# A change to a kernel

A Trainium2 kernel in Tile. Each change is traced through the code before it is run; then its result is given, and at the end why.

## The inputs

From the reference program:

~~~python
D_MODEL = 2048
BATCH = 1
SEQ = 256
DEPTH = 1
GRID_W = 64
CTX_LEN = 256
MIX_WIDTH = D_MODEL
POOL_WIDTH = MIX_WIDTH // 2
POOL_WINDOWS = (2, 4, 8, 16)
N_POOL_GROUPS = len(POOL_WINDOWS)
POOL_GROUP = POOL_WIDTH // N_POOL_GROUPS
MLSTM_WIDTH = MIX_WIDTH - POOL_WIDTH
MLSTM_HEADS = 4
MLSTM_HEAD_DIM = MLSTM_WIDTH // MLSTM_HEADS
CHUNK = 64
QK_CONV = 3
N_GROUPS = 4
EXPERTS_PER_GROUP = 8
N_EXPERTS = N_GROUPS * EXPERTS_PER_GROUP
TOP_K = 2
D_EXPERT = 512
EPS = 1e-6
Q0 = POOL_WIDTH
O0 = Q0 + MLSTM_WIDTH
K0 = O0 + MLSTM_WIDTH
V0 = K0 + MLSTM_WIDTH
G0 = V0 + MLSTM_WIDTH
IN_COLS = G0 + 4 * MLSTM_HEADS
kernel_name = "hymba_pool_mlstm_hmoe_dit_layer"
_drawn_inputs = setup_inputs
def setup_inputs(seed: int = 0) -> dict:
    key = jax.random.key(seed)
    ks = jax.random.split(key, 24)
    nrm = lambda k, s: jax.random.normal(k, s, jnp.float32)
    D = D_MODEL
    fb = jnp.linspace(3.0, 6.0, MLSTM_HEADS)
    zb = jnp.zeros((MLSTM_HEADS,), jnp.float32)
    gate_base = jnp.stack([zb, fb, zb, fb])
    return {
        "x": nrm(ks[0], (BATCH, SEQ, D)),
        "c": nrm(ks[1], (BATCH, D)),
        "ctx": nrm(ks[2], (BATCH, CTX_LEN, D)),
        "c_ctx": nrm(ks[3], (D,)),
        "w_mod": nrm(ks[4], (DEPTH, D, 6 * D)) * (0.5 * D ** -0.5),
        "b_mod": 0.02 * nrm(ks[5], (DEPTH, 6 * D)),
        "norm1_g": 1.0 + 0.02 * nrm(ks[6], (DEPTH, D)),
        "w_in": nrm(ks[7], (DEPTH, D, IN_COLS)) * D ** -0.5,
        "w_conv_q": nrm(ks[8], (DEPTH, QK_CONV, MLSTM_WIDTH)) * QK_CONV ** -0.5,
        "w_conv_k": nrm(ks[9], (DEPTH, QK_CONV, MLSTM_WIDTH)) * QK_CONV ** -0.5,
        "gate_bias": gate_base + 0.1 * nrm(ks[10], (DEPTH, 4, MLSTM_HEADS)),
        "head_norm_g": 1.0 + 0.02 * nrm(ks[11], (DEPTH, MLSTM_WIDTH)),
        "w_pool": nrm(ks[12], (DEPTH, N_POOL_GROUPS, POOL_GROUP, POOL_GROUP)) * POOL_GROUP ** -0.5,
        "pool_scale": 1.0 + 0.02 * nrm(ks[13], (DEPTH, POOL_WIDTH)),
        "w_out": nrm(ks[14], (DEPTH, MIX_WIDTH, D)) * MIX_WIDTH ** -0.5,
        "norm2_g": 1.0 + 0.02 * nrm(ks[15], (DEPTH, D)),
        "w_group": nrm(ks[16], (DEPTH, D, N_GROUPS)) * D ** -0.5,
        "b_group": 0.01 * nrm(ks[17], (DEPTH, N_GROUPS)),
        "w_router": nrm(ks[18], (DEPTH, D, N_EXPERTS)) * D ** -0.5,
        "b_router": 0.01 * nrm(ks[19], (DEPTH, N_EXPERTS)),
        "w1": nrm(ks[20], (DEPTH, N_EXPERTS, D, D_EXPERT)) * D ** -0.5,
        "w3": nrm(ks[21], (DEPTH, N_EXPERTS, D, D_EXPERT)) * D ** -0.5,
        "w2": nrm(ks[22], (DEPTH, N_EXPERTS, D_EXPERT, D)) * D_EXPERT ** -0.5,
        "final_g": 1.0 + 0.02 * nrm(ks[23], (D,)),
    }
def setup_inputs(seed=0):
    import zlib
    import numpy as np
    out = dict(_drawn_inputs(seed))
    spreads = {}
    factors = {'norm1_g': 8.0,
     'head_norm_g': 181.076,
     'pool_scale': 19.667,
     'norm2_g': 13.294,
     'b_group': 33.815,
     'b_router': 31.329,
     'final_g': 25.056,
     'ctx': 3.344,
     'c_ctx': 8.0,
     'w_conv_q': 8.0,
     'w_conv_k': 5.008}
    for name, (base, spread) in spreads.items():
        noise = np.random.default_rng([zlib.crc32(name.encode()), seed]).standard_normal(out[name].shape)
        drawn = base * np.exp(spread * noise) if base else spread * noise
        out[name] = __import__('jax').numpy.asarray(drawn.astype(out[name].dtype))
    for name, factor in factors.items():
        out[name] = (out[name] * factor).astype(out[name].dtype)
    return out
~~~

## The kernel

This version passes the check below. Parts that the changes do not touch are left out, as marked.

~~~python
from contextlib import ExitStack
import numpy as np
import concourse.bass as bass
import concourse.tile as tile
from concourse import mybir
from concourse._compat import with_exitstack
F32 = mybir.dt.float32
F32R = mybir.dt.float32r
I32 = mybir.dt.int32
AF = mybir.ActivationFunctionType
OP = mybir.AluOpType
D = 2048
T = 256
KT = 16
NH = 4
HD = 256
HA = HD + 1
NG = 4
EPG = 8
NE = 32
FF = 512
EPS = 1e-6
GRID = 64
WINDOWS = (2, 4, 8, 16)
Q0, O0, K0, V0, G0 = 1024, 2048, 3072, 4096, 5120
NEG = -1e30
CAP = 32
SLOT = NH * HA * 2
N_SLOTS = 23
LAST_BLOCKS = ((0, 512), (512, 512), (1024, 512), (1536, 256), (1792, 256))
KG = (1, 3, 4, 4, 4)
KG0 = tuple(sum(KG[:n]) for n in range(len(KG)))
LAST = len(KG) - 1
PA_K = {1: 16, 2: 8, 3: 4, 4: 4}
C_ID, C_SEL, C_IOTA, C_TIE, C_ONE = 0, 128, 130, 162, 174
C_MF, C_MB, C_PERM, C_ROW, C_UT = 175, 303, 431, 559, 567
C_A, C_B, C_N = 175, 567, 695
# ... lines 38 to 56 left out
    rows = T // GRID
    p = np.zeros((len(WINDOWS), T, T), np.float64)
    for g, w in enumerate(WINDOWS):
        def box(n):
            m = np.zeros((n, n))
            for t in range(n):
                lo, hi = max(t - w // 2, 0), min(t - w // 2 + w, n)
                m[t, lo:hi] = 1.0 / (hi - lo)
            return m
        p[g] = np.kron(box(rows), box(GRID)) - np.eye(T)
    pm = p.transpose(2, 0, 1).reshape(2, 128, len(WINDOWS), T).transpose(1, 2, 0, 3)
    return a, np.ascontiguousarray(pm.astype(np.float32).reshape(128, -1))
@with_exitstack
def hymba_kernel(ctx: ExitStack, tc: tile.TileContext, x, c, ctx_in, c_ctx, w_mod, b_mod, norm1_g, w_in,
# ... lines 71 to 76 left out
    big = ctx.enter_context(tc.tile_pool(name="big", bufs=N_SLOTS))
    cst = ctx.enter_context(tc.tile_pool(name="cst", bufs=1))
    sml = ctx.enter_context(tc.tile_pool(name="sml", bufs=2))
    psp = ctx.enter_context(tc.tile_pool(name="psp", bufs=8, space=bass.MemoryType.PSUM))
    uid = [0]
    def nm(s):
        uid[0] += 1
        return f"{s}_{uid[0]}"
    def slot(shape, dt=F32, name="s"):
        n = int(np.prod(shape[1:]))
        assert n <= SLOT
        return big.tile(shape, dt, name=nm(name), tag="slot")
    def ps(shape=(128, 512), name="ps"):
        return psp.tile(list(shape), F32, name=nm(name), tag="ps")
    SIZES = {"s2k": (512, 4), "s1k": (264, 3)}
    GROUP = {n: "s2k" for n in ("parts", "ev", "da", "he", "heT", "ye", "w", "gwr", "prm", "rbx", "cb")}
    GROUP.update({n: "s1k" for n in ("fT", "oh", "co", "cT", "ti", "cc", "ut")})
    def small(shape, name, dt=F32, bufs=None):
        tag = GROUP.get(name, name)
        if tag in SIZES:
            bufs = SIZES[tag][1]
        return sml.tile(shape, dt, name=nm(name), tag=tag, **({} if bufs is None else {"bufs": bufs}))
    def dump(name, ap):
        if dbg is not None and name in dbg:
            nc.gpsimd.dma_start(dbg[name], ap)
    act, dve, pe = nc.scalar, nc.vector, nc.tensor
    def mm(out_, lhsT, rhs, start, stop, **kw):
        pe.matmul(out_, lhsT, rhs, start=start, stop=stop, **kw)
    copy_turn = [0]
    def copy(dst, src):
        copy_turn[0] ^= 1
        if copy_turn[0]:
            act.activation(dst, src, AF.Copy)
        else:
            dve.tensor_copy(dst, src)
    def rsqrt(dst, v, w, scale):
        p = v.shape[0]
        a = small([128, 16], "rs_a")[:p, :w]
        b = small([128, 16], "rs_b")[:p, :w]
        dve.tensor_scalar(a, v, scale, EPS, op0=OP.mult, op1=OP.add)
        act.activation(b, a, AF.Sqrt)
        dve.reciprocal(dst, b)
        dve.tensor_tensor(b, dst, dst, op=OP.mult)
        dve.tensor_tensor(b, b, a, op=OP.mult)
        dve.tensor_scalar(b, b, -0.5, 1.5, op0=OP.mult, op1=OP.add)
        dve.tensor_tensor(dst, dst, b, op=OP.mult)
    PRE2 = 3
    SWITCH = 0
    ORDER = (4, 3, 2, 5)
    PRE = 3
    SIDE_STEPS = 54
    SIDE_END = 0.9
    DA_SHARE = (0, 5, 14, 14, 54)
    DA_FROM = (0, 0.05, 0.05, 0.05, 0.05, 0.05)
    DF_LAG = 7
    ON_POOL = (1, 4, 7, 10, 13, 15)
    LO_DVE = 0.6
    TAP_POOL = 0
    ADD_POOL = ()
    IN_COLS = {"k": K0, "v": V0, "q": Q0, "o": O0, "p": 0}
    in_order = {n: "kqkqvovopp" if n < LAST else "kkqqvvoopp" for n in range(LAST + 1)}
    jobs = []
    for n in range(LAST + 1):
        seen = {}
        if n:
            jobs.append(("gates", n))
        for kind in in_order[n]:
# ... lines 144 to 148 left out
    OUT_K = ((0, 4), (8,), (12,))
# ... lines 150 to 152 left out
        for cb in range(4):
# ... lines 154 to 157 left out
    N_GROUPS_OF = {"k": 4, "v": 4, "q": 2, "o": 2, "p": 2}
    def groups(job):
        if job[0] == "in":
            return N_GROUPS_OF[job[2]]
        return {"pool": 16, "out": 2}.get(job[0], 1)
    def weight(job):
        if job[0] in ("gates", "in"):
            return KG[job[1]] / (16 if job[0] == "gates" else 4)
        return 0.33 if job[0] == "pool" else 0.0 if job[0] in ("join", "route") else 1.0
# ... lines 167 to 170 left out
    da = []
# ... lines 172 to 175 left out
    def pa_steps(n):
        r = []
        for ch in range(2):
            r += [("pa", ch, n, kq) for kq in range(KT // PA_K[KG[n]])] + [("pc", ch, n)]
        return r + [("xn", n, jj) for jj in range(KG[n])]
    loaders = [j for j in jobs if j[0] in ("in", "out")]
    after = dict(zip(loaders, loaders[1:]))
    plan = [("xt", 0, 0)] + pa_steps(0) + [("split",) + loaders[0]]
    starts = [0] + [jobs.index(("gates", n)) for n in range(1, LAST + 1)] + [jobs.index(("join",)), len(jobs)]
    for n in range(LAST + 2):
# ... lines 186 to 192 left out
        def spread(ops, f0, f1):
            for i, op in enumerate(ops):
                items.append((t * (f0 + (f1 - f0) * (i + 0.5) / len(ops)), 2, op))
        if n == 0:
            spread([("xt", m, jj) for m in range(1, LAST + 1) for jj in range(KG[m])], 0.0, 0.3)
        if n < LAST:
            spread(pa_steps(n + 1), 0.0, 0.95)
        if n == LAST:
            spread([("side",)] * SIDE_STEPS, 0.02, SIDE_END)
        take = len(da) if n > LAST else min(len(da), DA_SHARE[n])
        if take:
            spread(da[:take], DA_FROM[n], 1.0)
            del da[:take]
        items.sort(key=lambda v: v[:2])
        plan += [v[2] for v in items]
    plan.append(("route", 3, 0))
    plan.insert(plan.index(("in", 0, "v", 1, 0)), ("late",))
    plan.insert(plan.index(("out", 1, 2, 8, 0)), ("wr",))
    plan.insert(plan.index(("route", 1, 0)), ("c0",))
    for op in [o for o in plan if o[0] == "df"] if DF_LAG else ():
        i = at = plan.index(op)
        lag = 0
        while lag < DF_LAG and at + 1 < len(plan) and plan[at + 1] != ("join", 0):
            at += 1
            lag += plan[at][0] in ("in", "pool", "out")
        plan.insert(at, plan.pop(i))
    stream, tiles, index, issued = [], {}, {}, [0]
    def add_load(key, src):
        index[key] = len(stream)
        stream.append((key, src))
    for op in plan:
        if op[0] == "da":
            _, ch, n, kq = op
            add_load(op, w_mod[:, ch * D + n * 512:ch * D + (n + 1) * 512]
                     .rearrange("(p k) f -> p k f", k=KT)[:, 4 * kq:4 * kq + 4, :])
        elif op[0] == "pa":
            _, ch, n, kq = op
            c0, nk = ch * D + 128 * KG0[n], PA_K[KG[n]]
            add_load(op, w_mod[:, c0:c0 + 128 * KG[n]]
                     .rearrange("(p k) f -> p k f", k=KT)[:, nk * kq:nk * kq + nk, :])
        elif op[0] == "split" and op[1] == "in":
            _, _, n, kind, b = op
            c0 = IN_COLS[kind] + 512 * b
            r0 = 128 * KG0[n]
            add_load(op, w_in[r0:r0 + 128 * KG[n], c0:c0 + 512].rearrange("(k p) f -> p k f", p=128))
        elif op[0] == "split":
            _, _, _, cb, k0 = op
            r0 = 128 * k0
            add_load(op, w_out[r0:r0 + 512, cb * 512:cb * 512 + 512].rearrange("(k p) f -> p k f", p=128))
    for g in range(8):
        for jq in range(4):
            for wi, w in ((0, w1), (1, w3)):
                for e in range(4):
                    add_load(("w13", g, jq, wi, e),
                             w[4 * g + e].rearrange("(p k) f -> p k f", k=KT)[:, 4 * jq:4 * jq + 4, :])
        if g == 7:
            for i, (c0, wd) in enumerate(LAST_BLOCKS):
                for e in range(4):
                    add_load(("w2", g, i, e), w2[4 * g + e].rearrange("(p k) d -> p k d", k=4)[:, :, c0:c0 + wd])
            break
        for k in range(4):
            for e in range(4):
                add_load(("w2", g, k, e), w2[4 * g + e].rearrange("(p k) d -> p k d", k=4)[:, k, :]
                         .rearrange("p (b d) -> p b d", d=512))
    pre_now = [PRE]
    def ahead(upto):
        while issued[0] < min(len(stream), upto):
            key, src = stream[issued[0]]
            t = slot(list(src.shape), F32, "raw")
            nc.sync.dma_start(t, src)
            tiles[key] = t
            issued[0] += 1
    def get(key, depth):
        ahead(index[key] + max(depth, 1))
        return tiles.pop(key)
    ca = cst.tile([128, C_A], F32, name="ca")
    scol = cst.tile([128, KT, 32], F32, name="scol")
    gacc = cst.tile([128, 512], F32, name="gacc")
    cc = small([128, KT, 2], "cc")
    prm0 = small([128, 128], "prm")
    nc.scalar.dma_start(cc[:, :, 0], c[0].rearrange("(p k) -> p k", k=KT))
    nc.scalar.dma_start(cc[:, :, 1], c_ctx.rearrange("(p k) -> p k", k=KT))
    xt = []
    for i in range(4):
        t = slot([128, D], name="x")
        nc.sync.dma_start(t, (x if i < 2 else ctx_in)[(i % 2) * 128:(i % 2) * 128 + 128, :])
        if i == 0:
            nc.sync.dma_start(ca, const_a[:, 0:C_A])
# ... lines 281 to 284 left out
    ident = ca[:, C_ID:C_ID + 128]
    one = ca[:, C_ONE:C_ONE + 1]
    ones = one.to_broadcast([128, 128])
    rbx = small([128, 512], "rbx")
    nc.gpsimd.memset(scol, 0.0)
    nc.gpsimd.memset(gacc, 0.0)
    sc1 = cst.tile([128, KT], F32, name="sc1")
    act.activation(scol[:, :, 0:2], cc, AF.Silu)
    dve.tensor_copy(sc1, scol[:, :, 0])
    ssq = cst.tile([128, 2, 4], F32, name="ssq")
    rstd1 = cst.tile([128, 4], F32, name="rstd1")
    scr = cst.tile([128, 2], F32, name="scr")
# ... lines 297 to 305 left out
    rsqrt(rstd1, ssq[:, 0, :], 4, 1.0 / D)
    dg = small([128, 4, 128], "parts")
    for i in range(4):
        dve.tensor_scalar(dg[:, i, :], ident, rstd1[:, i:i + 1], None, op0=OP.mult)
    rb_ps = ps(name="rbx")
    for i in range(4):
        mm(rb_ps[:, 128 * i:128 * i + 128], ones, dg[:, i, :], True, True)
    act.activation(rbx, rb_ps, AF.Copy)
    pcol_ps = ps(name="pcol")
    pe.transpose(pcol_ps[:, 0:48], prm0[0:48], ident[0:48, 0:48])
    pcol0 = cst.tile([128, 48], F32, name="pcol0")
    dve.tensor_copy(pcol0[:, 0:32], pcol_ps[:, 0:32])
    dve.tensor_scalar(pcol0[:, 32:48], pcol_ps[:, 32:48], 1.0, None, op0=OP.add)
    gw = cst.tile([128, KT, 32], F32, name="gw")
    pcol = cst.tile([128, 112], F32, name="pcol")
    gbc = cst.tile([128, 1], F32, name="gbc")
    pj = cst.tile([128, 3, KT], F32, name="pj")
    rb = cst.tile([128, 36], F32, name="rb")
    def do_late():
        nc.gpsimd.dma_start(gw, w_in[:, G0 - 16:].rearrange("(j p) f -> p j f", p=128))
        prm = small([128, 128], "prm")
        nc.gpsimd.dma_start(prm[0:16], norm2_g[0].rearrange("(j p) -> j p", p=128))
        nc.gpsimd.dma_start(prm[16:24], head_norm_g[0].rearrange("(j p) -> j p", p=128))
        nc.gpsimd.dma_start(prm[24:32], pool_scale[0].rearrange("(j p) -> j p", p=128))
        nc.gpsimd.dma_start(prm[32:56], w_conv_q[0].rearrange("t (j p) -> (t j) p", p=128))
        nc.gpsimd.dma_start(prm[56:80], w_conv_k[0].rearrange("t (j p) -> (t j) p", p=128))
        nc.gpsimd.dma_start(prm[80:112], b_mod[0, 3 * D:5 * D].rearrange("(j p) -> j p", p=128))
        p = ps(name="pcol")
        pe.transpose(p[:, 0:112], prm[0:112], ident[0:112, 0:112])
        act.activation(pcol, p[:, 0:112], AF.Copy)
        dve.memset(gbc, 0.0)
        for g, base in enumerate((0, 64, 32, 96)):
            nc.gpsimd.dma_start(gbc[base:base + 4, :], gate_bias[0, g].rearrange("(h o) -> h o", o=1))
        nc.gpsimd.dma_start(pj[:, 0, :], norm2_g[0].rearrange("(p k) -> p k", k=KT))
        nc.gpsimd.dma_start(pj[:, 1:3, :], b_mod[0, 3 * D:5 * D].rearrange("(c p k) -> p c k", p=128, k=KT))
        nc.gpsimd.dma_start(rb[:, 0:4], b_group.to_broadcast([128, 4]))
        nc.gpsimd.dma_start(rb[:, 4:36], b_router.to_broadcast([128, 32]))
    Acol = cst.tile([128, KT, 2], F32, name="Acol")
    Bcol = cst.tile([128, KT, 2], F32, name="Bcol")
    A2 = cst.tile([128, KT], F32, name="A2")
    B2 = cst.tile([128, KT], F32, name="B2")
    A2p = cst.tile([128, KT], F32, name="A2p")
    B2p = cst.tile([128, KT], F32, name="B2p")
    gbc_t, open_ps, open_da = {}, {}, {}
    xT, xh, xl = {}, {}, {}
    RING = 15
    FIRST = 12
    def do_pa(ch, n, kq):
        if kq == 0:
            open_ps[ch] = ps(name="ada")
        acc_ = open_ps[ch]
        w = get(("pa", ch, n, kq), pre_now[0])
        nk, wd = PA_K[KG[n]], 128 * KG[n]
        for i in range(nk):
            k = nk * kq + i
            q = k % 4
            mm(acc_[32 * q:32 * q + 32, 0:wd], scol[:, k, :], w[:, i, :], k < 4, k >= KT - 4)
    def do_pc(ch, n):
        nk = KG[n]
        wd = 128 * nk
        parts = small([128, 512], "parts")
# ... lines 367 to 372 left out
        def col(i):
            return pcol0[:, 16 * i + js.start:16 * i + js.stop, None].to_broadcast([128, nk, 2])
        if ch == 0:
            dve.tensor_tensor(Bcol[:, js, :], ov, col(1), op=OP.add)
        else:
            dve.tensor_tensor(Acol[:, js, :], ov, col(2), op=OP.add)
            dve.tensor_tensor(Acol[:, js, :], Acol[:, js, :], col(0), op=OP.mult)
    def do_xt(n, jj):
        if jj == 0:
            xT[n] = slot([128, KG[n], 512], F32, "xT")
        j = KG0[n] + jj
        p = ps(name="xtp")
        for i in range(4):
            pe.transpose(p[:, 128 * i:128 * i + 128], xt[i][:, 128 * j:128 * j + 128], ident)
        dve.tensor_tensor(xT[n][:, jj, :], p, rbx, op=OP.mult)
        if j == KT - 1:
            xt.clear()
    def do_xn(n, jj):
        if jj == 0:
            xh[n] = slot([128, KG[n], 512], F32R, "xh")
# ... lines 393 to 401 left out
        dve.tensor_tensor(l_, v, h_.bitcast(F32), op=OP.subtract)
    def gate_row(ch):
        if ch not in gbc_t:
            gbc_t[ch] = slot([128, D], name="gb")
            nc.gpsimd.memset(gbc_t[ch], 0.0)
            nc.gpsimd.dma_start(gbc_t[ch][0:1, :], b_mod[0:1, ch * D:(ch + 1) * D])
        return gbc_t[ch]
    def do_da(ch, n, kq):
        w = get(("da", ch, n, kq), pre_now[0])
        if kq == 0:
# ... lines 412 to 414 left out
        if (ch, n) in on_pool:
# ... lines 416 to 423 left out
        for q in range(4):
# ... lines 425 to 427 left out
            else:
                dve.scalar_tensor_tensor(a, w[:, q, :], sc1[:, k:k + 1], a, op0=OP.mult, op1=OP.add)
    def do_df(ch, n):
        a = open_da.pop((ch, n))
        js = slice(4 * n, 4 * n + 4)
        if ch in (3, 4):
# ... lines 434 to 453 left out
    parts_of = {}
    def do_split(key):
        raw = get(("split",) + key, pre_now[0])
        nk = raw.shape[1]
        hi = slot([128, nk, 512], F32R, "hi")
        lo = slot([128, nk, 512], F32R, "lo")
        act.activation(hi, raw, AF.Copy)
        d = 128 * round(4 * nk * LO_DVE)
        l_, r_, h_ = (t.rearrange("p k f -> p (k f)") for t in (lo, raw, hi.bitcast(F32)))
        dve.tensor_tensor(l_[:, 0:d], r_[:, 0:d], h_[:, 0:d], op=OP.subtract)
        nc.gpsimd.tensor_tensor(l_[:, d:], r_[:, d:], h_[:, d:], op=OP.subtract)
        parts_of[key] = (hi, lo)
    def mm3(out_, sh, sl, mh, ml, nk, first=True, last=True):
        for k in range(nk):
            for i, (a, b) in enumerate(((sh, mh), (sh, ml), (sl, mh))):
                mm(out_, a(k), b(k), first and k == 0 and i == 0, last and k == nk - 1 and i == 2)
    acc, done = {}, set()
    def accumulate(n, kind, dst, src, turn):
        if n == 0:
            if turn % 2:
                act.activation(dst, src, AF.Copy)
            else:
                dve.tensor_copy(dst, src)
        elif kind in ADD_POOL:
            t = small([128, 512], "ev")
            act.activation(t, src, AF.Copy)
            nc.gpsimd.tensor_tensor(dst, dst, t, op=OP.add)
        else:
            dve.tensor_tensor(dst, dst, src, op=OP.add)
    def do_in(n, kind, b, gi):
        hi, lo = parts_of["in", n, kind, b]
        p = ps(name="p" + kind)
# ... lines 486 to 492 left out
        else:
            tt = gi
            ts = slice(128 * tt, 128 * tt + 128)
            mm3(p, lambda k: xh[n][:, k, ts], lambda k: xl[n][:, k, ts],
                lambda k: hi[:, k, :], lambda k: lo[:, k, :], KG[n])
            if kind == "v":
                r = tt // 2
# ... lines 500 to 505 left out
                if kind not in acc:
                    acc[kind] = slot([128, 2, 1024], name=kind + "acc")
                accumulate(n, kind, acc[kind][:, tt, 512 * b:512 * b + 512], p, tt)
        if gi == N_GROUPS_OF[kind] - 1:
            parts_of.pop(("in", n, kind, b))
            done.add((n, kind, b))
    def do_gates(n):
        p = ps(name="pg")
        for k in range(KG[n]):
            j = KG0[n] + k
            r = slice(32 * k, 32 * k + 32)
            mm(p[r, :], gw[:, j, :], xT[n][:, k, :], True, True)
        r = slice(0, 32 * KG[n])
        dve.tensor_tensor(gacc[r], gacc[r], p[r, :], op=OP.add)
        del xT[n]
    cat, cat_done = {}, set()
    pool_s = {}
    def do_pool(gi):
        if gi == 0:
            pool_s["m"] = slot([128, NG, 2, 256], name="pm")
            nc.gpsimd.dma_start(pool_s["m"].rearrange("p a b c -> p (a b c)"), const_p)
            pool_s["w"] = slot([128, 8, 256], name="wp")
            nc.gpsimd.dma_start(pool_s["w"], w_pool[0].rearrange("g (k p) f -> p (g k) f", p=128))
            pool_s["d"] = slot([128, 8, 256], name="dT")
        ct = gi % 8
        p = ps(name="pd")
        if gi < 8:
            for st in range(2):
                mm(p[:, 0:256], acc["p"][:, st, 128 * ct:128 * ct + 128], pool_s["m"][:, ct // 2, st, :],
                   st == 0, st == 1)
            copy(pool_s["d"][:, ct, :], p[:, 0:256])
            if gi == 7:
                del acc["p"], pool_s["m"]
        else:
            if gi == 8:
                cat[0] = (slot([128, 8, 256], F32R, "cph"), slot([128, 8, 256], F32R, "cpl"))
            for k in range(2):
                mm(p[:, 0:256], pool_s["w"][:, 2 * (ct // 2) + k, 128 * (ct % 2):128 * (ct % 2) + 128],
                   pool_s["d"][:, 2 * (ct // 2) + k, :], k == 0, k == 1)
            to_cat(0, ct, p[:, 0:256], pcol[:, 24 + ct:25 + ct])
            if gi == 15:
                pool_s.clear()
    def to_cat(half, ct, src, scale):
        hi, lo = cat[half]
        act.activation(hi[:, ct, :], src, AF.Copy, scale=scale)
        dve.scalar_tensor_tensor(lo[:, ct, :], src, scale, hi[:, ct, :].bitcast(F32), op0=OP.mult, op1=OP.subtract)
    hb = {}
    sq = cst.tile([128, 2, 4], F32, name="sq")
    def do_out(part, cb, k0, gi):
        key = "out", part, cb, k0
        if part == 1:
            while 1 not in cat_done and next(side, 0) is None:
                pass
        hi, lo = parts_of[key]
        ch_, cl_ = cat[k0 // 8]
        tt = gi
        first, last = k0 == OUT_K[part][0], k0 == OUT_K[part][-1]
        if first:
            open_ps["out", tt] = ps(name="po")
        p = open_ps["out", tt]
        ts = slice(128 * tt, 128 * tt + 128)
        mm3(p, lambda k: ch_[:, k0 % 8 + k, ts], lambda k: cl_[:, k0 % 8 + k, ts],
            lambda k: hi[:, k, :], lambda k: lo[:, k, :], 4, first, last)
        if gi == 1:
            parts_of.pop(key)
        if last:
            del open_ps["out", tt]
            cs = slice(512 * cb, 512 * cb + 512)
            t = small([128, 512], "ev")
            if tt not in hb:
                hb[tt] = slot([128, D], name="h")
                nc.gpsimd.dma_start(hb[tt], x[128 * tt:128 * tt + 128, :])
            dve.tensor_tensor(t, p, gbc_t[2][:, cs], op=OP.mult)
            if part < 2:
                nc.gpsimd.tensor_tensor(hb[tt][:, cs], hb[tt][:, cs], t, op=OP.add)
            else:
                dve.tensor_tensor(hb[tt][:, cs], hb[tt][:, cs], t, op=OP.add)
                act.activation(t, hb[tt][:, cs], AF.Square, accum_out=sq[:, tt, cb:cb + 1])
    cols = cst.tile([128, 9, 8], F32, name="cols")
    sc = cst.tile([64, 8], F32, name="sc")
    mi = cst.tile([64, 2], F32, name="mi")
    st8 = cst.tile([128, 8, 2], F32, name="st8")
    rs8 = cst.tile([128, 8], F32, name="rs8")
    flo = cols[:, 7:9, :]
    fw, bw = slice(0, 4), slice(32, 36)
    def until(*key):
        while key not in done:
            yield
    def conv(dst, src, wcol):
        s = src.rearrange("p (r t) -> p r t", t=256)
        d = dst.rearrange("p (r t) -> p r t", t=256)
        act.activation(dst, src, AF.Copy, scale=wcol(1))
        dve.scalar_tensor_tensor(d[:, :, 1:], s[:, :, :255], wcol(0), d[:, :, 1:], op0=OP.mult, op1=OP.add)
        if TAP_POOL:
            act.activation(src, src, AF.Copy, scale=wcol(2))
            nc.gpsimd.tensor_tensor(d[:, :, :255], s[:, :, 1:], d[:, :, :255], op=OP.add)
        else:
            dve.scalar_tensor_tensor(d[:, :, :255], s[:, :, 1:], wcol(2), d[:, :, :255], op0=OP.mult, op1=OP.add)
        act.activation(dst, dst, AF.Silu)
    def mlstm():
        rows = slot([128, 2048], name="rows")
        r2 = slot([128, SLOT], name="rows2")
        nc.gpsimd.memset(rows, 0.0)
        nc.gpsimd.memset(r2[0:64, 0:1664], 0.0)
        w_rows = slot([128, 648], F32R, name="wrows")
        nmr, wsel = w_rows[:, 0:256], w_rows[:, 256:648]
        cb = small([128, C_B - C_A], "cb")
        nc.gpsimd.dma_start(cb, const_a[:, C_A:C_B])
        nc.gpsimd.memset(sc, 0.0)
        nc.gpsimd.memset(mi, 0.0)
        act.activation(wsel[:, 0:128], ident, AF.Copy)
        act.activation(wsel[:, 128:384], cb[:, C_MF - C_A:C_MF - C_A + 256], AF.Copy)
        act.activation(wsel[:, 384:392], cb[:, C_ROW - C_A:C_ROW - C_A + 8], AF.Copy)
        gp = ps(name="gp")
        mm(gp, cb[:, C_PERM - C_A:C_PERM - C_A + 128], gacc, True, True)
        G = rows[:, 0:512]
        dve.tensor_scalar(G, gp, gbc, None, op0=OP.add)
        tmp = rows[:, 512:1024]
        fr = slice(64, 128)
        dve.scalar_tensor_tensor(tmp[fr], G[fr], -1.0, G[fr], op0=OP.mult, op1=OP.max)
        act.activation(tmp[fr], tmp[fr], AF.Exp, scale=-1.0)
        act.activation(tmp[fr], tmp[fr], AF.Ln, bias=1.0)
        yield
        LF = rows[0:64, 1024:1536]
        dve.scalar_tensor_tensor(LF, G[fr], 0.0, tmp[fr], op0=OP.min, op1=OP.subtract)
        IG = G[0:64]
        CS = rows[0:64, 1536:1536 + 257]
        zz = rows[0:64, 1800:2048]
        A, R, M, B = (r2[0:64, 256 * i:256 * i + 256] for i in range(4))
        WI, FL, RX = r2[0:64, 1024:1280], r2[0:64, 1280:1536], r2[0:64, 1536:1664]
        def scan(out_, in_, init, kind, rs, rev):
            n = in_.shape[-1]
            o = out_[:, ::-1] if rev else out_
            i = in_[:, ::-1] if rev else in_
            if kind == "add":
                dve.tensor_tensor_scan(o, one[rs].to_broadcast([4, n]), i, init, op0=OP.mult, op1=OP.add)
            else:
                dve.tensor_tensor_scan(o, i, i, init, op0=OP.max, op1=OP.max)
        scan(CS[fw, 0:256], LF[fw, 256:512], 0.0, "add", fw, True)
        scan(CS[bw, 1:257], LF[bw, 256:512], 0.0, "add", bw, False)
        dve.tensor_tensor(A[fw], CS[fw, 1:257], IG[fw, 256:512], op=OP.add)
        dve.tensor_tensor(A[bw], CS[bw, 0:256], IG[bw, 256:512], op=OP.add)
# ... lines 648 to 684 left out
        for i, src in enumerate((A[:, 0:128], A[:, 128:256], R[:, 0:128], R[:, 128:256], RX,
                                 WI[:, 0:128], WI[:, 128:256], FL[:, 0:128])):
# ... lines 687 to 689 left out
        def heads(p, a, b):
            return p[:, 64 * a:64 * b].rearrange("p (a d h) -> p a d h", d=2, h=32)[:, :, :, 0:NH]
# ... lines 692 to 745 left out
                    p = ps(name="pc")
# ... lines 747 to 756 left out
        for h in range(NH):
# ... lines 758 to 837 left out
            for ct in range(2 * h - 2, 2 * h + 2):
                p = ps(name="mt")
                for tt in range(2):
                    pe.transpose(p[:, 128 * tt:128 * tt + 128],
                                 nums[0][:, ct // 2 % 2, 0, tt, 128 * (ct % 2):128 * (ct % 2) + 128], ident)
                to_cat(1, ct, p[:, 0:256], pcol[:, 16 + ct:17 + ct])
            cat_done.add(h)
            yield
        del acc["o"]
    lg, wr_t = [], []
    ut = small([128, 128], "ut")
    rbc = cst.tile([128, 36], F32, name="rbc")
    def do_route(cb):
        wr = wr_t[0]
        for jj in range(0, 4, 2):
            p = ps(name="ht")
            for u in range(2):
                j = 4 * cb + jj + u
                for tt in range(2):
                    pe.transpose(p[:, 256 * u + 128 * tt:256 * u + 128 * tt + 128],
                                 hb[tt][:, 128 * j:128 * j + 128], ident)
            for u in range(2):
                j = 4 * cb + jj + u
                f = small([128, 256], "fT")
                if u:
                    act.activation(f, p[:, 256:512], AF.Copy, scale=A2[:, j:j + 1])
                else:
                    dve.tensor_scalar(f, p[:, 0:256], A2[:, j:j + 1], None, op0=OP.mult)
                for tt in range(2):
                    mm(lg[tt][:, 0:36], f[:, 128 * tt:128 * tt + 128], wr[:, j, :], j == 0, j == KT - 1)
    side = mlstm()
    def do_join():
        for _ in side:
            pass
        wr = wr_t[0]
        nc.gpsimd.dma_start(ut, const_a[:, C_B:C_N])
        lg.extend((ps(name="lg0"), ps(name="lg1")))
        act.activation(scr[:, 1:2], one, AF.Sqrt)
    def do_c0():
        wr = wr_t[0]
        c0 = ps(name="c0")
        for j in range(KT):
            mm(c0[:, 0:36], B2[:, j:j + 1].to_broadcast([128, 128]), wr[:, j, :], j == 0, j == KT - 1)
        dve.tensor_tensor(rbc, c0[:, 0:36], rb, op=OP.add)
    for op in plan:
        kind, a = op[0], op[1:]
        if op == (("pool", 0), ("pool", 8), ("out", 0, 0, 0, 0), ("in", LAST, "p", 0, 0), ("in", LAST, "o", 0, 0))[SWITCH]:
            pre_now[0] = PRE2
        if kind == "side":
            next(side, None)
        elif kind == "split":
            do_split(a)
        elif kind == "gates":
            do_gates(a[0])
        elif kind == "join":
            do_join()
        elif kind == "late":
            do_late()
        elif kind == "c0":
            do_c0()
        elif kind == "wr":
            wr = slot([128, KT, 36], name="wr")
            nc.gpsimd.dma_start(wr[:, :, 0:4], w_group[0].rearrange("(j p) f -> p j f", p=128))
            nc.gpsimd.dma_start(wr[:, :, 4:36], w_router[0].rearrange("(j p) f -> p j f", p=128))
            wr_t.append(wr)
        elif kind == "route":
            do_route(a[0])
        else:
            {"pa": do_pa, "pc": do_pc, "xt": do_xt, "xn": do_xn, "da": do_da, "df": do_df, "in": do_in, "pool": do_pool,
             "out": do_out}[kind](*a)
    ahead(index["w13", 0, 0, 0, 0] + FIRST)
    s2 = cst.tile([128, 2], F32, name="s2")
    rstd2 = cst.tile([128, 2], F32, name="rstd2")
    dve.tensor_reduce(s2, sq, axis=mybir.AxisListType.X, op=OP.add)
    rsqrt(rstd2, s2, 2, 1.0 / D)
    L = cst.tile([128, 2, 36], F32, name="L")
    for tt in range(2):
        dve.scalar_tensor_tensor(L[:, tt, :], lg[tt][:, 0:36], rstd2[:, tt:tt + 1], rbc, op0=OP.mult, op1=OP.add)
    dump("L", L.rearrange("p a b -> p (a b)"))
    def bc(ap, n):
        return ap[:, :, None].to_broadcast([128, 2, n])
    def first_max(v, n, tie, mx, oh):
        s = small([128, 2, 8], "fm_s")[:, :, 0:n]
        t = small([128, 2], "fm_t")
        dve.tensor_reduce(mx, v, axis=mybir.AxisListType.X, op=OP.max)
        dve.tensor_tensor(s, v, bc(mx, n), op=OP.is_equal)
        dve.tensor_tensor(s, s, tie[:, None, :].to_broadcast([128, 2, n]), op=OP.mult)
        dve.tensor_reduce(t, s, axis=mybir.AxisListType.X, op=OP.max)
        dve.tensor_tensor(oh, s, bc(t, n), op=OP.is_equal)
    rt = cst.tile([128, 2, 40], F32, name="rt")
    gmx, m1, m2, sg, se, pg, w1c, w2c = (cst.tile([128, 2], F32, name=f"rt{i}") for i in range(8))
# ... lines 929 to 932 left out
    t32 = cst.tile([128, 2, 32], F32, name="t32")
    for tt in range(2):
# ... lines 935 to 943 left out
    mk = cst.tile([128, 2, 32], F32, name="mk")
    def by_group(dst, tt, src):
        dve.tensor_tensor(dst[:, tt].rearrange("p (g e) -> p g e", e=EPG),
                          goh[:, tt, :, None].to_broadcast([128, NG, EPG]),
                          src[:, tt, None, :].to_broadcast([128, NG, EPG]), op=OP.mult)
    dve.tensor_tensor(x8, e1, e2, op=OP.add)
    pos_t = cst.tile([128, 2, 32], F32, name="pos")
    for tt in range(2):
# ... lines 952 to 959 left out
    def places(g, val):
        oh = small([128, 2, 128], "oh")
        for tt in range(2):
            for e in range(4):
                ee = 4 * g + e
                dve.tensor_scalar(oh[:, tt, 32 * e:32 * e + 32], iota, pos_t[:, tt, ee:ee + 1], val(tt, ee),
                                  op0=OP.is_equal, op1=OP.mult)
        return oh
    def gather_part(xg, oh, j4):
        p = ps(name="pg")
        for u in range(4):
            for tt in range(2):
                mm(p[:, 128 * u:128 * u + 128], hb[tt][:, 4 * j4 + u:D:KT], oh[:, tt, :], tt == 0, tt == 1)
        for u in range(4):
            j = 4 * j4 + u
            src = p[:, 128 * u:128 * u + 128]
            if u % 2:
                dve.tensor_scalar(xg[:, j, :], src, A2p[:, j:j + 1], B2p[:, j:j + 1], op0=OP.mult, op1=OP.add)
            else:
                act.activation(xg[:, j, :], src, AF.Identity, scale=A2p[:, j:j + 1], bias=B2p[:, j:j + 1])
    def gather_start(g):
        return slot([128, KT, 128], name="xg"), places(g, lambda tt, ee: rstd2[:, tt:tt + 1])
    def scatter_w(g):
        co = places(g, lambda tt, ee: cw[:, tt, ee:ee + 1])
        cT = small([128, 2, 128], "cT")
        p = ps(name="pct")
        for tt in range(2):
            pe.transpose(p[:, 128 * tt:128 * tt + 128], co[:, tt, :], ident)
        dve.tensor_copy(cT.rearrange("p a b -> p (a b)"), p[:, 0:256])
        return cT
    acc_h = []
    fs = cst.tile([128, 2, 8], F32, name="fs")
    fg_t = []
    def finish_block(tt, i, cs):
        t = small([128, 512], "ev")
        act.activation(t[:, 0:cs.stop - cs.start], acc_h[tt][:, cs], AF.Square, accum_out=fs[:, tt, i:i + 1])
        dve.tensor_tensor(acc_f[tt][:, cs], acc_h[tt][:, cs], fg_t[0][:, cs], op=OP.mult)
    cw = cst.tile([128, 2, 32], F32, name="cw")
    ov = cst.tile([128, 2, 32], F32, name="ov")
    ovi = cst.tile([1, 1], I32, name="ovi")
    def choose():
# ... lines 1001 to 1016 left out
        for tt in range(2):
# ... lines 1018 to 1022 left out
        ovs = cst.tile([128, 1], F32, name="ovs")
# ... lines 1024 to 1029 left out
    for g in range(8):
# ... lines 1031 to 1046 left out
        he = small([128, 512], "he")
        act.activation(he, h1, AF.Silu)
        dve.tensor_tensor(he, he, h3, op=OP.mult)
# ... lines 1050 to 1052 left out
        heT = small([128, 4, 128], "heT")
        act.activation(heT, p.rearrange("p (a b) -> p a b", b=128), AF.Copy)
        cT = scatter_w(g)
        if g < 7:
# ... lines 1057 to 1059 left out
        def scatter(yp, cs):
            wd = cs.stop - cs.start
            ye = small([128, 512], "ye")[:, 0:wd]
            dve.tensor_tensor(ye, yp, gbc_t[5][:, cs], op=OP.mult)
            for tt in range(2):
                p = ps(name="sc")[:, 0:wd]
                mm(p, cT[:, tt, :], ye, True, True)
                dve.tensor_tensor(acc_h[tt][:, cs], (acc_h if g else hb)[tt][:, cs], p, op=OP.add)
        if g == 0:
            acc_h = [slot([128, D], name="acc") for _ in range(2)]
        if g < 7:
            yp = [ps(name="yp") for _ in range(4)]
            for k in range(4):
                ws = [get(("w2", g, k, e), RING) for e in range(4)]
                for b in range(4):
                    for e in range(4):
                        mm(yp[b][32 * e:32 * e + 32, :], heT[:, k, 32 * e:32 * e + 32], ws[e][:, b, :],
                           k == 0, k == 3)
            for b in range(4):
                scatter(yp[b], slice(512 * b, 512 * b + 512))
        else:
            fg_t.append(slot([128, D], name="fg"))
            nc.gpsimd.dma_start(fg_t[0][0:1, :], final_g.rearrange("(o f) -> o f", o=1))
            for b in range(4):
                p = ps(name="fg")
                mm(p, one[0:1].to_broadcast([1, 128]), fg_t[0][0:1, 512 * b:512 * b + 512], True, True)
                copy(fg_t[0][:, 512 * b:512 * b + 512], p)
            acc_f = [slot([128, D], name="accf") for _ in range(2)]
            act.activation(scr[:, 0:1], one, AF.Sqrt)
            for i, (c0, wd) in enumerate(LAST_BLOCKS):
                yp = ps(name="yp")[:, 0:wd]
                for e in range(4):
                    w = get(("w2", g, i, e), RING)
                    for k in range(4):
                        mm(yp[32 * e:32 * e + 32, :], heT[:, k, 32 * e:32 * e + 32], w[:, k, :], k == 0, k == 3)
                scatter(yp, slice(c0, c0 + wd))
                for tt in range(2):
                    finish_block(tt, i, slice(c0, c0 + wd))
    n_over = nc.values_load(ovi[0:1, 0:1], min_val=0, max_val=2 * T)
    with tc.If(n_over > 0):
        drm = tc.tile_pool(name="drm", bufs=1, space=bass.MemoryType.DRAM)
        with drm as dp:
            ovd = dp.tile([NE, 128, 2], F32, name="ovd")
# ... lines 1103 to 1151 left out
    fs2 = cst.tile([128, 2], F32, name="fs2")
    fr_ = cst.tile([128, 2], F32, name="fr")
# ... lines 1154 to 1161 left out
_INS = ['x', 'c', 'ctx', 'c_ctx', 'w_mod', 'b_mod', 'norm1_g', 'w_in', 'w_conv_q', 'w_conv_k', 'gate_bias',
        'head_norm_g', 'w_pool', 'pool_scale', 'w_out', 'norm2_g', 'w_group', 'b_group', 'w_router', 'b_router',
        'w1', 'w3', 'w2', 'final_g']
def build(inputs, dbg_shapes=None):
    import concourse.bacc as bacc
    nc = bacc.Bacc("TRN2", target_bir_lowering=False, num_devices=1)
    arrays, args = {}, []
    ca, cp = shape_constants()
    for name in _INS + ['const_a', 'const_p']:
        a = np.ascontiguousarray({'const_a': ca, 'const_p': cp}[name] if name.startswith('const_') else inputs[name])
        arrays[f"in_{name}_dram"] = a
        args.append(nc.dram_tensor(f"in_{name}_dram", a.shape, mybir.dt.from_np(a.dtype), kind="ExternalInput").ap())
    args.append(nc.dram_tensor("out_0_dram", (1, T, D), F32, kind="ExternalOutput").ap())
    dbg = None
    if dbg_shapes:
        dbg = {n: nc.dram_tensor(f"dbg_{n}", s, F32, kind="ExternalOutput").ap() for n, s in dbg_shapes.items()}
    with tile.TileContext(nc) as tc:
        hymba_kernel(tc, *args, dbg=dbg)
    return nc, arrays
def kernel(**inputs):
    from concourse.bass_utils import run_bass_kernel_spmd
    nc, arrays = build(inputs)
    r = run_bass_kernel_spmd(nc, [arrays], core_ids=[0])
    return r.results[0]["out_0_dram"]
~~~

## The check

Each version is built for the chip and then run in the instruction-level simulator with its race detector on. The run must end, and the outputs must be finite and agree with the reference within bounds. A version can fail by a data race, a semaphore race, a deadlock, NaN or inf, wrong values, a read of memory that it has not written, or a refusal by the build. The simulator fills memory that was never written with NaN and refuses most reads of bytes that still belong to an earlier tile. Tile gives a tile its slot at its first write; tiles of one tag take their slots in the order in which the code first writes them, while other ready work may be reordered; a deadlock over slots is found when the kernel is built. The race detector takes semaphore waits and drains, with what follows from them, as order. Queue order serves between TensorE's matmuls and transposes, except in the row-tile case below; on another engine it does not order a compute instruction's write after an earlier compute instruction's read, whatever the distance. It also counts as data races, when nothing orders them, two engines on one PSUM bank and 32-partition quadrant, reads included; two matmuls from different row tiles of one tiling mode into one bank and quadrant; and two Pool instructions in which different Q7 cores both read or both write the same 16 partitions, the cores being counted from each operand's start partition. A wait on an engine's compute instruction covers its earlier compute instructions. Most reads of SBUF or PSUM bytes last written under another tensor's name are refused, padding included.

## Change 1, to the kernel above

~~~diff
--- before.py
+++ after.py
@@ -89,7 +89,7 @@
     def ps(shape=(128, 512), name="ps"):
         return psp.tile(list(shape), F32, name=nm(name), tag="ps")
     SIZES = {"s2k": (512, 4), "s1k": (264, 3)}
-    GROUP = {n: "s2k" for n in ("parts", "ev", "da", "he", "heT", "ye", "w", "gwr", "prm", "rbx", "cb")}
+    GROUP = {n: "s2k" for n in ("parts", "ev", "da", "he", "heT", "ye", "w", "gwr", "prm", "rbx")}
     GROUP.update({n: "s1k" for n in ("fT", "oh", "co", "cT", "ti", "cc", "ut")})
     def small(shape, name, dt=F32, bufs=None):
         tag = GROUP.get(name, name)
@@ -120,6 +120,7 @@
         dve.tensor_tensor(b, b, a, op=OP.mult)
         dve.tensor_scalar(b, b, -0.5, 1.5, op0=OP.mult, op1=OP.add)
         dve.tensor_tensor(dst, dst, b, op=OP.mult)
+    GB_AHEAD = 12
     PRE2 = 3
     SWITCH = 0
     ORDER = (4, 3, 2, 5)
@@ -208,6 +209,11 @@
     plan.append(("route", 3, 0))
     plan.insert(plan.index(("in", 0, "v", 1, 0)), ("late",))
     plan.insert(plan.index(("out", 1, 2, 8, 0)), ("wr",))
+    plan.insert(plan.index(("in", 1, "k", 1, 0)), ("late2",))
+    plan.insert(plan.index(("in", LAST - 1, "o", 0, 0)), ("cb",))
+    for ch in (2, 5):
+        first = plan.index(next(o for o in plan if o[:2] == ("da", ch)))
+        plan.insert(max(first - GB_AHEAD, 0), ("gb", ch))
     plan.insert(plan.index(("route", 1, 0)), ("c0",))
     for op in [o for o in plan if o[0] == "df"] if DF_LAG else ():
         i = at = plan.index(op)
@@ -221,7 +227,16 @@
         index[key] = len(stream)
         stream.append((key, src))
     for op in plan:
-        if op[0] == "da":
+        if op == ("pool", 0):
+            add_load("pm", const_p)
+            add_load("wp", w_pool[0].rearrange("g (k p) f -> p (g k) f", p=128))
+        elif op == ("out", 0, 0, 4, 1):
+            for tt in range(2):
+                add_load(("h", tt), x[128 * tt:128 * tt + 128, :])
+        elif op == ("wr",):
+            add_load("wr", (w_group[0].rearrange("(j p) f -> p j f", p=128),
+                            w_router[0].rearrange("(j p) f -> p j f", p=128)))
+        elif op[0] == "da":
             _, ch, n, kq = op
             add_load(op, w_mod[:, ch * D + n * 512:ch * D + (n + 1) * 512]
                      .rearrange("(p k) f -> p k f", k=KT)[:, 4 * kq:4 * kq + 4, :])
@@ -258,8 +273,13 @@
     def ahead(upto):
         while issued[0] < min(len(stream), upto):
             key, src = stream[issued[0]]
-            t = slot(list(src.shape), F32, "raw")
-            nc.sync.dma_start(t, src)
+            if key == "wr":
+                t = slot([128, KT, 36], name="wr")
+                nc.sync.dma_start(t[:, :, 0:4], src[0])
+                nc.sync.dma_start(t[:, :, 4:36], src[1])
+            else:
+                t = slot(list(src.shape), F32, "raw")
+                nc.sync.dma_start(t, src)
             tiles[key] = t
             issued[0] += 1
     def get(key, depth):
@@ -321,18 +341,17 @@
     gbc = cst.tile([128, 1], F32, name="gbc")
     pj = cst.tile([128, 3, KT], F32, name="pj")
     rb = cst.tile([128, 36], F32, name="rb")
+    prms = []
     def do_late():
         nc.gpsimd.dma_start(gw, w_in[:, G0 - 16:].rearrange("(j p) f -> p j f", p=128))
         prm = small([128, 128], "prm")
+        prms.append(prm)
         nc.gpsimd.dma_start(prm[0:16], norm2_g[0].rearrange("(j p) -> j p", p=128))
         nc.gpsimd.dma_start(prm[16:24], head_norm_g[0].rearrange("(j p) -> j p", p=128))
         nc.gpsimd.dma_start(prm[24:32], pool_scale[0].rearrange("(j p) -> j p", p=128))
         nc.gpsimd.dma_start(prm[32:56], w_conv_q[0].rearrange("t (j p) -> (t j) p", p=128))
         nc.gpsimd.dma_start(prm[56:80], w_conv_k[0].rearrange("t (j p) -> (t j) p", p=128))
         nc.gpsimd.dma_start(prm[80:112], b_mod[0, 3 * D:5 * D].rearrange("(j p) -> j p", p=128))
-        p = ps(name="pcol")
-        pe.transpose(p[:, 0:112], prm[0:112], ident[0:112, 0:112])
-        act.activation(pcol, p[:, 0:112], AF.Copy)
         dve.memset(gbc, 0.0)
         for g, base in enumerate((0, 64, 32, 96)):
             nc.gpsimd.dma_start(gbc[base:base + 4, :], gate_bias[0, g].rearrange("(h o) -> h o", o=1))
@@ -340,6 +359,10 @@
         nc.gpsimd.dma_start(pj[:, 1:3, :], b_mod[0, 3 * D:5 * D].rearrange("(c p k) -> p c k", p=128, k=KT))
         nc.gpsimd.dma_start(rb[:, 0:4], b_group.to_broadcast([128, 4]))
         nc.gpsimd.dma_start(rb[:, 4:36], b_router.to_broadcast([128, 32]))
+    def do_late2():
+        p = ps(name="pcol")
+        pe.transpose(p[:, 0:112], prms[0][0:112], ident[0:112, 0:112])
+        act.activation(pcol, p[:, 0:112], AF.Copy)
     Acol = cst.tile([128, KT, 2], F32, name="Acol")
     Bcol = cst.tile([128, KT, 2], F32, name="Bcol")
     A2 = cst.tile([128, KT], F32, name="A2")
@@ -509,7 +532,7 @@
         if gi == N_GROUPS_OF[kind] - 1:
             parts_of.pop(("in", n, kind, b))
             done.add((n, kind, b))
-    def do_gates(n):
+    def do_gates(n, _=0):
         p = ps(name="pg")
         for k in range(KG[n]):
             j = KG0[n] + k
@@ -522,10 +545,8 @@
     pool_s = {}
     def do_pool(gi):
         if gi == 0:
-            pool_s["m"] = slot([128, NG, 2, 256], name="pm")
-            nc.gpsimd.dma_start(pool_s["m"].rearrange("p a b c -> p (a b c)"), const_p)
-            pool_s["w"] = slot([128, 8, 256], name="wp")
-            nc.gpsimd.dma_start(pool_s["w"], w_pool[0].rearrange("g (k p) f -> p (g k) f", p=128))
+            pool_s["m"] = get("pm", pre_now[0]).rearrange("p (a b c) -> p a b c", a=NG, b=2)
+            pool_s["w"] = get("wp", pre_now[0])
             pool_s["d"] = slot([128, 8, 256], name="dT")
         ct = gi % 8
         p = ps(name="pd")
@@ -573,8 +594,7 @@
             cs = slice(512 * cb, 512 * cb + 512)
             t = small([128, 512], "ev")
             if tt not in hb:
-                hb[tt] = slot([128, D], name="h")
-                nc.gpsimd.dma_start(hb[tt], x[128 * tt:128 * tt + 128, :])
+                hb[tt] = get(("h", tt), pre_now[0])
             dve.tensor_tensor(t, p, gbc_t[2][:, cs], op=OP.mult)
             if part < 2:
                 nc.gpsimd.tensor_tensor(hb[tt][:, cs], hb[tt][:, cs], t, op=OP.add)
@@ -602,22 +622,20 @@
         else:
             dve.scalar_tensor_tensor(d[:, :, :255], s[:, :, 1:], wcol(2), d[:, :, :255], op0=OP.mult, op1=OP.add)
         act.activation(dst, dst, AF.Silu)
+    cb = []
     def mlstm():
-        rows = slot([128, 2048], name="rows")
+        rows = cb.pop()
         r2 = slot([128, SLOT], name="rows2")
-        nc.gpsimd.memset(rows, 0.0)
         nc.gpsimd.memset(r2[0:64, 0:1664], 0.0)
         w_rows = slot([128, 648], F32R, name="wrows")
         nmr, wsel = w_rows[:, 0:256], w_rows[:, 256:648]
-        cb = small([128, C_B - C_A], "cb")
-        nc.gpsimd.dma_start(cb, const_a[:, C_A:C_B])
         nc.gpsimd.memset(sc, 0.0)
         nc.gpsimd.memset(mi, 0.0)
         act.activation(wsel[:, 0:128], ident, AF.Copy)
-        act.activation(wsel[:, 128:384], cb[:, C_MF - C_A:C_MF - C_A + 256], AF.Copy)
-        act.activation(wsel[:, 384:392], cb[:, C_ROW - C_A:C_ROW - C_A + 8], AF.Copy)
+        act.activation(wsel[:, 128:384], cb[0][:, C_MF - C_A:C_MF - C_A + 256], AF.Copy)
+        act.activation(wsel[:, 384:392], cb[0][:, C_ROW - C_A:C_ROW - C_A + 8], AF.Copy)
         gp = ps(name="gp")
-        mm(gp, cb[:, C_PERM - C_A:C_PERM - C_A + 128], gacc, True, True)
+        mm(gp, cb[0][:, C_PERM - C_A:C_PERM - C_A + 128], gacc, True, True)
         G = rows[:, 0:512]
         dve.tensor_scalar(G, gp, gbc, None, op0=OP.add)
         tmp = rows[:, 512:1024]
@@ -626,11 +644,12 @@
         act.activation(tmp[fr], tmp[fr], AF.Exp, scale=-1.0)
         act.activation(tmp[fr], tmp[fr], AF.Ln, bias=1.0)
         yield
-        LF = rows[0:64, 1024:1536]
+        LF = rows[0:64, 512:1024]
         dve.scalar_tensor_tensor(LF, G[fr], 0.0, tmp[fr], op0=OP.min, op1=OP.subtract)
         IG = G[0:64]
         CS = rows[0:64, 1536:1536 + 257]
         zz = rows[0:64, 1800:2048]
+        del cb[0]
         A, R, M, B = (r2[0:64, 256 * i:256 * i + 256] for i in range(4))
         WI, FL, RX = r2[0:64, 1024:1280], r2[0:64, 1280:1536], r2[0:64, 1536:1664]
         def scan(out_, in_, init, kind, rs, rev):
@@ -847,7 +866,7 @@
     lg, wr_t = [], []
     ut = small([128, 128], "ut")
     rbc = cst.tile([128, 36], F32, name="rbc")
-    def do_route(cb):
+    def do_route(cb, _=0):
         wr = wr_t[0]
         for jj in range(0, 4, 2):
             p = ps(name="ht")
@@ -866,7 +885,7 @@
                 for tt in range(2):
                     mm(lg[tt][:, 0:36], f[:, 128 * tt:128 * tt + 128], wr[:, j, :], j == 0, j == KT - 1)
     side = mlstm()
-    def do_join():
+    def do_join(_=0):
         for _ in side:
             pass
         wr = wr_t[0]
@@ -879,32 +898,25 @@
         for j in range(KT):
             mm(c0[:, 0:36], B2[:, j:j + 1].to_broadcast([128, 128]), wr[:, j, :], j == 0, j == KT - 1)
         dve.tensor_tensor(rbc, c0[:, 0:36], rb, op=OP.add)
+    def do_side():
+        next(side, None)
+    def do_wr():
+        wr_t.append(get("wr", pre_now[0]))
+    def do_cb():
+        rows = slot([128, 2048], name="rows")
+        nc.gpsimd.memset(rows[:, 0:1024], 0.0)
+        nc.gpsimd.memset(rows[:, 1536:2048], 0.0)
+        nc.gpsimd.dma_start(rows[:, 1024:1024 + C_B - C_A], const_a[:, C_A:C_B])
+        cb.extend((rows[:, 1024:1536], rows))
+    do = dict(pa=do_pa, pc=do_pc, xt=do_xt, xn=do_xn, da=do_da, df=do_df, gb=gate_row, gates=do_gates, pool=do_pool,
+              out=do_out, side=do_side, join=do_join, route=do_route, late=do_late, late2=do_late2, cb=do_cb,
+              wr=do_wr, c0=do_c0, split=lambda *key: do_split(key))
+    do["in"] = do_in
     for op in plan:
         kind, a = op[0], op[1:]
         if op == (("pool", 0), ("pool", 8), ("out", 0, 0, 0, 0), ("in", LAST, "p", 0, 0), ("in", LAST, "o", 0, 0))[SWITCH]:
             pre_now[0] = PRE2
-        if kind == "side":
-            next(side, None)
-        elif kind == "split":
-            do_split(a)
-        elif kind == "gates":
-            do_gates(a[0])
-        elif kind == "join":
-            do_join()
-        elif kind == "late":
-            do_late()
-        elif kind == "c0":
-            do_c0()
-        elif kind == "wr":
-            wr = slot([128, KT, 36], name="wr")
-            nc.gpsimd.dma_start(wr[:, :, 0:4], w_group[0].rearrange("(j p) f -> p j f", p=128))
-            nc.gpsimd.dma_start(wr[:, :, 4:36], w_router[0].rearrange("(j p) f -> p j f", p=128))
-            wr_t.append(wr)
-        elif kind == "route":
-            do_route(a[0])
-        else:
-            {"pa": do_pa, "pc": do_pc, "xt": do_xt, "xn": do_xn, "da": do_da, "df": do_df, "in": do_in, "pool": do_pool,
-             "out": do_out}[kind](*a)
+        do[kind](*a)
     ahead(index["w13", 0, 0, 0, 0] + FIRST)
     s2 = cst.tile([128, 2], F32, name="s2")
     rstd2 = cst.tile([128, 2], F32, name="rstd2")
@@ -1067,6 +1079,9 @@
                 dve.tensor_tensor(acc_h[tt][:, cs], (acc_h if g else hb)[tt][:, cs], p, op=OP.add)
         if g == 0:
             acc_h = [slot([128, D], name="acc") for _ in range(2)]
+        if g == 6:
+            fg_t.append(slot([128, D], name="fg"))
+            nc.gpsimd.dma_start(fg_t[0][0:1, :], final_g.rearrange("(o f) -> o f", o=1))
         if g < 7:
             yp = [ps(name="yp") for _ in range(4)]
             for k in range(4):
@@ -1078,8 +1093,6 @@
             for b in range(4):
                 scatter(yp[b], slice(512 * b, 512 * b + 512))
         else:
-            fg_t.append(slot([128, D], name="fg"))
-            nc.gpsimd.dma_start(fg_t[0][0:1, :], final_g.rearrange("(o f) -> o f", o=1))
             for b in range(4):
                 p = ps(name="fg")
                 mm(p, one[0:1].to_broadcast([1, 128]), fg_t[0][0:1, 512 * b:512 * b + 512], True, True)
~~~

### Trace

**Step 1. The diff in order.**
- `GROUP`: `cb` leaves tag `s2k` (4 buffers).
- Plan: `late2`, `cb` and two `gb` operations enter; `GB_AHEAD = 12`.
- Stream: `pm`, `wp`, `("h", tt)` and `wr` become loads in tag `slot` (23), issued on `nc.sync`.
- `ahead`: a branch for the two-part `wr`.
- `do_late` is cut; `do_late2` writes `pcol` through one PSUM tile.
- `do_pool`, `do_out` and `do_wr` use `get`.
- `mlstm`: `rows` comes from `do_cb`; the constants sit in `rows[:, 1024:1416]`; `LF` moves to columns 512 to 1023.
- Dispatch becomes a dictionary, with dummy arguments in `do_gates`, `do_route` and `do_join`.
- `fg` is written at g = 6.

**Step 2. Does every name and dispatch resolve?** `cb = []` comes after the loops that bind `cb` as an integer (`_, _, _, cb, k0 = op`), and the parameters named `cb` in `do_out` and `do_route` are local. `cb.extend((rows[:, 1024:1536], rows))` followed by `rows = cb.pop()` leaves the view at `cb[0]`. The generator first runs at a `side` operation in stage 4, while `("cb",)` stands before `("in", 3, "o", 0, 0)`, so the list is filled. `split=lambda *key: do_split(key)` rebuilds the tuple that `a` was. Operations such as `("route", 1, 0)` and `("join", 0)` carry the extra zero that the new arguments absorb. These names hold.

**Step 3. Bytes of `rows`.** `C_B - C_A` = 567 − 175 = 392, so the DMA fills columns 1024 to 1415. The memsets fill 0 to 1023 and 1536 to 2047. Columns 1416 to 1535 stay unwritten. Reads through `cb[0]`: MF and MB at 0 to 255, PERM at 256 to 383, ROW at 384 to 391. All are inside 392. `CS` covers 1536 to 1792 and `zz` 1800 to 2047, both zeroed. No printed read touches 1416 to 1535; `del cb[0]` only drops a Python name.

**Step 4. Does the new `LF` overlap `tmp` while it is read?** `tmp[fr]` is partitions 64 to 127 of columns 512 to 1023; `LF` is partitions 0 to 63 of the same columns. They are disjoint. Both tensor inputs, `G[fr]` and `tmp[fr]`, start at partition 64, the same quadrant, so the Trainium skill's hang condition for a Vector instruction with inputs in different quadrants does not arise. All of `LF` is written before the scans. Lines 648 to 684 are left out, so a later scratch use of `tmp[0:64]` cannot be checked.

**Step 5. `pcol` later.** `prm` is loaded in `late` (stage 0) and transposed before `("in", 1, "k", 1, 0)`, the third input job of stage 1. Who reads `pcol` earlier? `do_pc` reads `pcol0`. `to_cat` comes much later. `do_df` is partly hidden, but stage 1 takes five `da` entries spread over 0.05 to 1.0, so with four weight loads to each group the `df` is the fifth, near 0.9. `late2` precedes it. `prms` keeps a Python reference; lifetimes follow accessors, since the passing code keeps `prm0`, `dg` and `rbx` named for ever with four buffers and still reaches `he`, `heT` and `ye`.

**Step 6. Pressure on `s2k` meanwhile.** Between `late` and `late2` the tag holds `prm`, a `parts`, and possibly an open `da` tile. That is at most about three together out of four. Taking out `cb` relieves the tag later. The one extra `ps` tile in `late2` is the one removed from `late`.

**Step 7. The stream.** The order of the stream is the plan order. At `("pool", 0)`, `get("pm", 3)` issues `pm`, `wp` and one more; `get("wp", 3)` leaves two beyond. `const_p` is [128, 2048], and 4 × 2 × 256 = 2048 fits the rearrange. `wp` is [128, 8, 256], 2048 of 2056 elements. `wr` has columns 0 to 3 and 4 to 35 written by two DMAs, all 36. These are plain same-dtype copies, legal on the sync queue.

**Step 8. `h` is requested before its position?** The loads are added at `("out", 0, 0, 4, 1)`, but `do_out` with tt = 0 already has `last` true at k0 = 4, gi = 0. `get(("h", 0), 3)` calls `ahead(index + 3)`, which first issues any loads lying between. Their keys stay in `tiles` until asked for, so nothing is lost. A few raw tiles may be early by that amount.

**Step 9. Slots, end of stage 3.** Accumulators: the printed shapes give one slot each for o and p and show v in two halves; taking k as two and q as one by token counts gives seven. With `xT[4]`, `xh` and `xl` for stages 3 and 4 (4), and the early `rows` (1), the sum is 13. Three raws and two hi/lo pairs give 20, under 23. Stage 4 start: 7 + 1 + 2 + `rows`, `r2`, `wrows` + one gate row = 14, plus 7 is 21.

**Step 10. Gate rows.** Stages 1 to 3 take 5 + 14 + 14 = 33 `da` entries. With `ORDER = (4, 3, 2, 5)`, channel 2 begins at entry 40 and channel 5 after it, both in stage 4. Each row is now held from twelve operations before its first load. The `gate_row` guard makes a later call return the same tile. The middle of stage 4, where the hidden mLSTM tiles live, cannot be totalled; a stall over slots there is possible but not shown.

**Step 11. `fg` at g = 6.** Before it come the prefetched w2 tiles. Could `fg` wait on them in a ring? Each is freed by matmuls into `yp` that need `heT` and the weight, not `fg`; the scatter uses existing `acc_h`. Some slot therefore frees. Row 0 alone is loaded, and only `[0:1]` is read before `copy` fills the rest block by block.

**Step 12. Order between engines.** The moved DMAs from the Pool queue to the sync queue lose their queue neighbours, but Tile tracks the write to each tile and its readers. `do_cb`'s memsets and DMA are on disjoint columns; both memsets start at partition 0, so each Q7 core keeps its own sixteen partitions.

**Step 13. Weighing.** No printed line gives a certain fault. The riskiest new access is the reuse of `rows` for constants and then `LF`; it is closed by the 392-column bound and by `LF = rows[0:64, 512:1024]` lying opposite `tmp[fr]`. The residual risk is a slot deadlock in stage 4 from earlier gate rows. The forecast is a pass.

Verdict before the run: it passes the check (chance of passing: 73 in 100).

### Result

The version passed the check.

## Why change 1 passed

A near version deadlocked:

~~~text
DeadlockException: Deadlock detected!
Tile parts_374_2302 (needed by I-2303, InstActivation from kernel.py::390) is waiting for a slot of tag 's2k' of pool 'sml' (bufs=4); all of that tag's slots are held by cb_368_2256, da_277_1577, da_358_2178, da_373_2294.
If the tiles on a line above must be live at the same time, raise bufs= for their tag or give some of them another tag.
  line 1193, in kernel: nc, arrays = build(inputs)
  line 1188, in build: with tile.TileContext(nc) as tc:
~~~

From that version to this one:

~~~diff
--- before.py
+++ after.py
@@ -90,5 +90,5 @@
         return psp.tile(list(shape), F32, name=nm(name), tag="ps")
     SIZES = {"s2k": (512, 4), "s1k": (264, 3)}
-    GROUP = {n: "s2k" for n in ("parts", "ev", "da", "he", "heT", "ye", "w", "gwr", "prm", "rbx", "cb")}
+    GROUP = {n: "s2k" for n in ("parts", "ev", "da", "he", "heT", "ye", "w", "gwr", "prm", "rbx")}
     GROUP.update({n: "s1k" for n in ("fT", "oh", "co", "cT", "ti", "cc", "ut")})
     def small(shape, name, dt=F32, bufs=None):
@@ -625,7 +625,6 @@
     cb = []
     def mlstm():
-        rows = slot([128, 2048], name="rows")
+        rows = cb.pop()
         r2 = slot([128, SLOT], name="rows2")
-        nc.gpsimd.memset(rows, 0.0)
         nc.gpsimd.memset(r2[0:64, 0:1664], 0.0)
         w_rows = slot([128, 648], F32R, name="wrows")
@@ -646,9 +645,10 @@
         act.activation(tmp[fr], tmp[fr], AF.Ln, bias=1.0)
         yield
-        LF = rows[0:64, 1024:1536]
+        LF = rows[0:64, 512:1024]
         dve.scalar_tensor_tensor(LF, G[fr], 0.0, tmp[fr], op0=OP.min, op1=OP.subtract)
         IG = G[0:64]
         CS = rows[0:64, 1536:1536 + 257]
         zz = rows[0:64, 1800:2048]
+        del cb[0]
         A, R, M, B = (r2[0:64, 256 * i:256 * i + 256] for i in range(4))
         WI, FL, RX = r2[0:64, 1024:1280], r2[0:64, 1280:1536], r2[0:64, 1536:1664]
@@ -904,6 +904,9 @@
         wr_t.append(get("wr", pre_now[0]))
     def do_cb():
-        cb.append(small([128, C_B - C_A], "cb"))
-        nc.gpsimd.dma_start(cb[0], const_a[:, C_A:C_B])
+        rows = slot([128, 2048], name="rows")
+        nc.gpsimd.memset(rows[:, 0:1024], 0.0)
+        nc.gpsimd.memset(rows[:, 1536:2048], 0.0)
+        nc.gpsimd.dma_start(rows[:, 1024:1024 + C_B - C_A], const_a[:, C_A:C_B])
+        cb.extend((rows[:, 1024:1536], rows))
     do = dict(pa=do_pa, pc=do_pc, xt=do_xt, xn=do_xn, da=do_da, df=do_df, gb=gate_row, gates=do_gates, pool=do_pool,
               out=do_out, side=do_side, join=do_join, route=do_route, late=do_late, late2=do_late2, cb=do_cb,
~~~

The weak place is tag `s2k`, with four buffers by `"s2k": (512, 4)`. The change moves the load of `const_a[:, C_A:C_B]` from inside `mlstm` to `do_cb`, planned before `("in", LAST - 1, "o", 0, 0)`, while its printed readers, the `wsel` copies and the `gp` matmul, stay in `mlstm`, which starts in the last stage.

The near version did this with `small([128, C_B - C_A], "cb")`. Its message lists the four holders: `cb_368_2256`, `da_277_1577`, `da_358_2178`, `da_373_2294`. `parts_374_2302`, needed by I-2303, found no slot. The likely cycle: the readers of `cb` come after input work that needs `Acol` and `Bcol` from that `parts`; the lines giving the three `da` tiles back are left out.

This version drops `"cb"` from `GROUP` and puts the constants in `rows[:, 1024:1024 + C_B - C_A]`, a tile of tag `slot` that `mlstm` takes with `cb.pop()`. Three `da` tiles plus `parts` then fit four buffers, and no extra tile is made, since `mlstm` needed `rows` anyway. In the kernel before the change, `cb` shared `s2k` too, but it was first written inside `mlstm`, close to its readers. The deciding rule, that a tile waits while all slots of its tag are held, is in the message.

On a chip. No chip run of this version is shown, and a pass in the simulator leaves that open.

The trace in hindsight. The forecast was right. Its last step rested on the 392-column bound and on `LF`; the slot deadlock it left open was one from gate rows, in tag `slot`, not the pressure on `s2k` that the near run exposes. Step 6 came nearest with "Taking out `cb` relieves the tag later", but counted only from `late` to `late2`, not the later window with three `da` tiles and a `parts`.

Step 5 is false in "the `df` is the fifth, near 0.9": it is the seventh entry and so falls in stage 2, and the `DF_LAG = 7` loop then moves it further, past up to seven `in`, `pool` or `out` operations. `late2` still precedes it.

Step 7 is false in "`get("pm", 3)` issues `pm`, `wp` and one more": the `get` of the load before `pm` in the stream, also of depth 3, has already issued `pm` and `wp`, so at most one load is new there. Nothing in the forecast hangs on it.

Step 9's `k` and `q` shapes were guessed; step 10's entry order is left out. The pass settles the slot-deadlock doubt of steps 10 and 13, and the doubt of step 4 about unseen `rows` scratch, for this run.

To carry over. When a load is moved earlier than its readers, count the tag's slots over the whole new lifetime, including accumulators held open by a lag, and not only around the new write. Reusing a tile already needed, in a tag with room, avoids the extra holder.
